# A change to a kernel

A Trainium2 kernel in Tile. Each change is traced through the code before it is run; then its result is given, and at the end why.

## The reference

~~~python
import math
import jax, jax.numpy as jnp
from jax import lax
import numpy as np
D_MODEL = 2048
BATCH = 1
SEQ = 2048
DEPTH = 1
D_MIX = D_MODEL
C_CONV = D_MIX // 2
HEAD_DIM = 64
N_HEADS = (D_MIX - C_CONV) // HEAD_DIM
N_KV = 2
GROUP = N_HEADS // N_KV
ATTN_W = N_HEADS * HEAD_DIM
KV_W = N_KV * HEAD_DIM
CONV_WIDTH = 31
WINDOW = 128
BLOCK = 128
LN_EPS = 1e-5
NEG_INF = -1e30
DEEPNORM_ALPHA = (2 * DEPTH) ** 0.25
DEEPNORM_BETA = (8 * DEPTH) ** -0.25
SPLIT_SIZES = (C_CONV, C_CONV, C_CONV, ATTN_W, KV_W, KV_W, ATTN_W)
D_IN = sum(SPLIT_SIZES)
SPLIT_POINTS = tuple(int(p) for p in np.cumsum(SPLIT_SIZES)[:-1])
kernel_name = "hybrid_conformer_conv_swa_sink_deepnorm"
def layer_norm(x, g, b):
    xf = x.astype(jnp.float32)
    mu = jnp.mean(xf, axis=-1, keepdims=True)
    var = jnp.mean(jnp.square(xf - mu), axis=-1, keepdims=True)
    y = (xf - mu) * lax.rsqrt(var + LN_EPS)
    return (y * g.astype(jnp.float32) + b.astype(jnp.float32)).astype(x.dtype)
def conformer_conv_branch(u_val, u_glu, conv_w, conv_b, ln_g, ln_b):
    h = u_val * jax.nn.sigmoid(u_glu)
    h = lax.conv_general_dilated(
        h, conv_w[:, None, :].astype(h.dtype), window_strides=(1,),
        padding=[(CONV_WIDTH - 1, 0)],
        dimension_numbers=("NWC", "WIO", "NWC"),
        feature_group_count=C_CONV) + conv_b
    h = layer_norm(h, ln_g, ln_b)
    return jax.nn.silu(h)
def swa_sink_attention(q, k, v, sinks):
    B, S, _ = q.shape
    nb = S // BLOCK
    q = q.reshape(B, nb, BLOCK, N_KV, GROUP, HEAD_DIM)
    k = k.reshape(B, nb, BLOCK, N_KV, HEAD_DIM)
    v = v.reshape(B, nb, BLOCK, N_KV, HEAD_DIM)
    pad = ((0, 0), (1, 0), (0, 0), (0, 0), (0, 0))
    kk = jnp.concatenate([jnp.pad(k, pad)[:, :-1], k], axis=2)
    vv = jnp.concatenate([jnp.pad(v, pad)[:, :-1], v], axis=2)
    scale = HEAD_DIM ** -0.5
    scores = jnp.einsum("bnqkgd,bnskd->bnkgqs", q, kk).astype(jnp.float32) * scale
    qi = jnp.arange(BLOCK)[:, None]
    si = jnp.arange(2 * BLOCK)[None, :]
    diff = qi + BLOCK - si
    band = (diff >= 0) & (diff < WINDOW)
    blk = jnp.arange(nb)[:, None, None]
    valid = band[None] & ((blk > 0) | (si >= BLOCK)[None])
    scores = jnp.where(valid[None, :, None, None], scores, NEG_INF)
    sink = sinks.astype(jnp.float32).reshape(1, 1, N_KV, GROUP, 1, 1)
    m = jnp.maximum(jnp.max(scores, axis=-1, keepdims=True), sink)
    p = jnp.exp(scores - m)
    denom = jnp.sum(p, axis=-1, keepdims=True) + jnp.exp(sink - m)
    probs = (p / denom).astype(vv.dtype)
    out = jnp.einsum("bnkgqs,bnskd->bnqkgd", probs, vv)
    return out.reshape(B, S, ATTN_W)
def hybrid_layer(x, w_in, b_in, conv_w, conv_b, conv_ln_g, conv_ln_b, sinks,
                 w_out, b_out, ln_g, ln_b):
    proj = jnp.einsum("bsd,de->bse", x, w_in) + b_in
    c_val, c_glu, c_gate, q, k, v, a_gate = jnp.split(proj, SPLIT_POINTS, axis=-1)
    y_conv = conformer_conv_branch(c_val, c_glu, conv_w, conv_b, conv_ln_g, conv_ln_b)
    y_conv = y_conv * jax.nn.silu(c_gate)
    y_attn = swa_sink_attention(q, k, v, sinks) * jax.nn.silu(a_gate)
    y = jnp.concatenate([y_conv, y_attn], axis=-1)
    y = jnp.einsum("bse,ed->bsd", y, w_out) + b_out
    return layer_norm(DEEPNORM_ALPHA * x + y, ln_g, ln_b)
def setup_inputs(seed: int = 0) -> dict:
    key = jax.random.key(seed)
    ks = jax.random.split(key, 12)
    f32 = jnp.float32
    x = jax.random.normal(ks[0], (BATCH, SEQ, D_MODEL), f32)
    w_in = jax.random.normal(ks[1], (DEPTH, D_MODEL, D_IN), f32) * D_MODEL ** -0.5
    b_in = jax.random.normal(ks[2], (DEPTH, D_IN), f32) * 0.02
    conv_w = jax.random.normal(ks[3], (DEPTH, CONV_WIDTH, C_CONV), f32) * CONV_WIDTH ** -0.5
    conv_b = jax.random.normal(ks[4], (DEPTH, C_CONV), f32) * 0.02
    conv_ln_g = 1.0 + 0.1 * jax.random.normal(ks[5], (DEPTH, C_CONV), f32)
    conv_ln_b = 0.02 * jax.random.normal(ks[6], (DEPTH, C_CONV), f32)
    sinks = 0.5 * jax.random.normal(ks[7], (DEPTH, N_HEADS), f32)
    w_out = (jax.random.normal(ks[8], (DEPTH, D_MIX, D_MODEL), f32)
             * D_MIX ** -0.5 * DEEPNORM_BETA)
    b_out = jax.random.normal(ks[9], (DEPTH, D_MODEL), f32) * 0.02
    ln_g = 1.0 + 0.1 * jax.random.normal(ks[10], (DEPTH, D_MODEL), f32)
    ln_b = 0.02 * jax.random.normal(ks[11], (DEPTH, D_MODEL), f32)
    return {"x": x, "w_in": w_in, "b_in": b_in, "conv_w": conv_w, "conv_b": conv_b,
            "conv_ln_g": conv_ln_g, "conv_ln_b": conv_ln_b, "sinks": sinks,
            "w_out": w_out, "b_out": b_out, "ln_g": ln_g, "ln_b": ln_b}
def reference(x, w_in, b_in, conv_w, conv_b, conv_ln_g, conv_ln_b, sinks,
              w_out, b_out, ln_g, ln_b):
    h = x
    for l in range(DEPTH):
        h = hybrid_layer(h, w_in[l], b_in[l], conv_w[l], conv_b[l], conv_ln_g[l],
                         conv_ln_b[l], sinks[l], w_out[l], b_out[l], ln_g[l], ln_b[l])
    return h
_drawn_inputs = setup_inputs
def setup_inputs(seed=0):
    import zlib
    import numpy as np
    out = dict(_drawn_inputs(seed))
    spreads = {}
    factors = {'b_in': 8.0,
     'conv_b': 8.0,
     'conv_ln_g': 3.658,
     'conv_ln_b': 8.0,
     'sinks': 8.0,
     'b_out': 3.325,
     'ln_b': 2.926}
    for name, (base, spread) in spreads.items():
        noise = np.random.default_rng([zlib.crc32(name.encode()), seed]).standard_normal(out[name].shape)
        drawn = base * np.exp(spread * noise) if base else spread * noise
        out[name] = __import__('jax').numpy.asarray(drawn.astype(out[name].dtype))
    for name, factor in factors.items():
        out[name] = (out[name] * factor).astype(out[name].dtype)
    return out
~~~

## The kernel

This version passes the check below. Parts that the changes do not touch are left out, as marked.

~~~python
from collections import deque
import concourse.bass as bass
import concourse.tile as tile
from concourse import mybir
from concourse.masks import make_identity, make_lower_triangular, make_upper_triangular
from concourse._compat import with_exitstack
F32 = mybir.dt.float32
F32R = mybir.dt.float32r
I32 = mybir.dt.int32
U32 = mybir.dt.uint32
AF = mybir.ActivationFunctionType
ALU = mybir.AluOpType
AX = mybir.AxisListType
P = 128
S = 2048
D = 2048
CC = 1024
NH = 16
HD = 64
TAPS = 31
EPS = 1e-5
ALPHA = 2.0 ** 0.25
NEG = -1e30
SC = 512
NCH = S // SC
# ... lines 26 to 41 stand in the diff
    nc = tc.nc
    V, A, G, T = nc.vector, nc.scalar, nc.gpsimd, nc.tensor
    ORDER = col_tiles()
    const = ctx.enter_context(tc.tile_pool(name="const", bufs=1))
    slots = ctx.enter_context(tc.tile_pool(name="slots", bufs=NSLOT))
    wraw = ctx.enter_context(tc.tile_pool(name="wraw", bufs=3))
    wspl = ctx.enter_context(tc.tile_pool(name="wspl", bufs=3))
    hpool = ctx.enter_context(tc.tile_pool(name="hpool", bufs=3))
    small = ctx.enter_context(tc.tile_pool(name="small", bufs=4))
    dram = ctx.enter_context(tc.tile_pool(name="dram", bufs=1, space=bass.MemoryType.DRAM))
# ... lines 52 to 54 left out
    ps_pt = ctx.enter_context(tc.tile_pool(name="ps_pt", bufs=1, space=bass.MemoryType.PSUM))
    ps_pv = ctx.enter_context(tc.tile_pool(name="ps_pv", bufs=1, space=bass.MemoryType.PSUM))
    queue = []
    def dma(out, in_):
        if queue:
            with tc.issue_after(queue.pop()):
                queue.append(nc.sync.dma_start(out=out, in_=in_).ins)
        else:
            queue.append(nc.sync.dma_start(out=out, in_=in_).ins)
    def slot(name, dt=F32):
        return slots.tile([P, 512], dt, tag="slot", name=name)
    def acc_bank(name):
        return ps_acc.tile([P, 512], F32, tag="acc", name=name)
    def cv_bank(name):
        return ps_cv.tile([P, 512], F32, tag="cv", name=name)
    def left_banks(name):
        return [f(f"{name}_{i}") for i, f in enumerate((acc_bank, acc_bank, cv_bank, cv_bank))]
    def score_banks(name):
        sc = ps_sc.tile([P, 2, 512], F32, tag="sc", name=f"{name}_s")
        return [sc[:, 0, :], sc[:, 1, :]]
    def right_banks(name):
        return score_banks(name) + [ps_pt.tile([P, 512], F32, tag="pt", name=f"{name}_t"),
                                    ps_pv.tile([P, 512], F32, tag="pv", name=f"{name}_v")]
    cst = const.tile([P, NCONST], F32, name="cst")
# ... lines 79 to 81 left out
    make_upper_triangular(nc, m_le, val=1.0, diag=True)
    m_gt = const.tile([P, P], F32, name="m_gt")
    make_lower_triangular(nc, m_gt, val=1.0, diag=False)
    m_jgt = const.tile([P, P], F32, name="m_jgt")
    make_upper_triangular(nc, m_jgt, val=1.0, diag=False)
    ones = const.tile([P, P], F32R, name="ones")
# ... lines 88 to 95 stand in the diff
        G.memset(t[:, 4 * P:5 * P].bitcast(F32), 0.0)
    for t in kl:
        G.memset(t.bitcast(F32), 0.0)
    vt = const.tile([P, 5, 2, P], F32R, name="vt")
    G.memset(vt.bitcast(F32), 0.0)
    def bc(t):
# ... lines 102 to 104 left out
    def copy(dst, src):
        A.activation(out=dst, in_=src, func=AF.Copy)
    def lo_part(eng, dst, src, hi):
        eng.tensor_tensor(out=dst, in0=src, in1=hi.bitcast(F32), op=ALU.subtract)
    def rsqrt_steps(v, y, tmp):
        st = [
            lambda: V.tensor_scalar(out=tmp.bitcast(I32), in0=v.bitcast(I32), scalar1=1, scalar2=None,
                                    op0=ALU.logical_shift_right),
            lambda: V.tensor_scalar(out=y.bitcast(I32), in0=tmp.bitcast(I32), scalar1=-1, scalar2=1597463007,
                                    op0=ALU.mult, op1=ALU.add),
        ]
        for _ in range(3):
            st += [
                lambda: V.tensor_tensor(out=tmp, in0=v, in1=y, op=ALU.mult),
                lambda: V.tensor_tensor(out=tmp, in0=tmp, in1=y, op=ALU.mult),
                lambda: V.tensor_scalar(out=tmp, in0=tmp, scalar1=-0.5, scalar2=1.5, op0=ALU.mult, op1=ALU.add),
                lambda: V.tensor_tensor(out=y, in0=y, in1=tmp, op=ALU.mult),
            ]
        return st
    def half_silu_parts(src, scale, bias, name):
        u, t = slot(name + "u"), slot(name + "t")
        A.activation(out=u, in_=src, func=AF.Identity, scale=scale, bias=bias)
        A.activation(out=t, in_=src, func=AF.Tanh, scale=scale, bias=bias)
        return u, t
    def silu_mul(dst, u, t):
        V.scalar_tensor_tensor(out=dst, in0=t, scalar=1.0, in1=u, op0=ALU.add, op1=ALU.mult)
    xraw = {}
    xs = {}
# ... lines 133 to 146 stand in the diff
        dma(out=cst, in_=consts)
        V.tensor_scalar(out=half[:, 0:42], in0=cst[:, O_BIN:O_BIN + 42], scalar1=0.5, scalar2=None, op0=ALU.mult)
        V.tensor_scalar(out=half[:, 42:58], in0=cst[:, O_CG:O_CG + 16], scalar1=0.5, scalar2=None, op0=ALU.mult)
        V.tensor_scalar(out=nsink, in0=cst[:, O_SK:O_SK + 16], scalar1=-1.0, scalar2=None, op0=ALU.mult)
    def load_x(c, k):
        t = xraw[c, k] = slot(f"xr{c}_{k}")
        dma(out=t, in_=xT[c, k])
    def split_x(c, k):
        t = xraw.pop((c, k))
        hi, lo = slot(f"xh{c}_{k}", F32R), slot(f"xl{c}_{k}", F32R)
# ... lines 157 to 193 stand in the diff
        lo_part(V, lo, src, hi)
    def mean_bcast(key, name):
        hi, lo = st.pop(key)
        ps = cv_bank(name)
        T.matmul(ps, ones, hi, start=True, stop=False)
        T.matmul(ps, ones, lo, start=False, stop=True)
        return ps
    def conv_mean(c):
        ps = mean_bcast("csplit", f"mu{c}")
        mu = slot(f"mus{c}")
# ... lines 204 to 210 stand in the diff
                if j == 0:
                    st["vsum"] = q
                else:
                    s = slot(f"vsum{c}_{j}")
                    G.tensor_tensor(out=s, in0=st["vsum"], in1=q, op=ALU.add)
# ... lines 216 to 238 stand in the diff
            for i in range(2):
                qs = st["q", 2 * r + i][kv]
                o = sc[:, kv * 2 + i, :]
                T.matmul(o, qs[:, b * P:(b + 1) * P], ks[kv][:, b * P:b * P + 256], start=True, stop=False)
                T.matmul(o, qs[:, b * P:(b + 1) * P], kl[kv][:, b * P:b * P + 256], start=False, stop=True)
        pr = slot(f"pr{c}_{r}_{b}")
        p3 = pr.rearrange("p (u j) -> p u j", u=4)
# ... lines 246 to 250 left out
        sm = small.tile([P, 5, 4], F32, tag="sm", name=f"sm{c}_{r}_{b}")
        V.tensor_reduce(out=sm[:, 0, :], in_=p3, op=ALU.max, axis=AX.X)
        V.scalar_tensor_tensor(out=sm[:, 1, :], in0=sm[:, 0, :], scalar=-(HD ** -0.5), in1=nsink[:, 4 * r:4 * r + 4],
                               op0=ALU.mult, op1=ALU.min)
        V.tensor_tensor(out=sm[:, 2, :], in0=sm[:, 1, :], in1=cst[:, O_SK + 4 * r:O_SK + 4 * r + 4], op=ALU.add)
        for u in range(4):
            A.activation(out=p3[:, u, :], in_=p3[:, u, :], func=AF.Exp, scale=HD ** -0.5, bias=sm[:, 1, u:u + 1],
                         accum_out=sm[:, 3, u:u + 1])
# ... lines 259 to 265 stand in the diff
        pt = ps_pt.tile([P, 4, P], F32, tag="pt", name=f"pt{c}_{r}_{b}")
        for u in range(4):
            T.transpose(out=pt[:, u, :], in_=pr[:, u * P:(u + 1) * P], identity=ident)
        res = []
        for n, m in (("c", m_le), ("u", m_gt)):
            raw = slot(f"pm{n}{c}_{r}_{b}")
            hi, lo = slot(f"ph{n}{c}_{r}_{b}", F32R), slot(f"pl{n}{c}_{r}_{b}", F32R)
# ... lines 273 to 277 left out
    def att_values(c, r, b):
        res = st.pop(("pm", r, b))
        pv = ps_pv.tile([P, 2, 256], F32, tag="pv", name=f"pv{c}_{r}_{b}")
        for kv in range(2):
            mv = slice(kv * 256, kv * 256 + 256)
            mm = []
            for n, (hi, lo) in enumerate(res):
                v = vt[:, b + 1 - n]
                mm.append((pv[:, kv, :], v[:, kv, :], hi[:, mv]))
                mm.append((pv[0:HD, kv, :], v[:, kv, 0:HD], lo[:, mv]))
            mm = [mm[0], mm[1], mm[3], mm[2]]
# ... lines 289 to 307 stand in the diff
            u = st["u"] = slot(f"gu{c}_{j}")
            A.activation(out=u, in_=ps, func=AF.Identity, scale=0.5, bias=bh)
# ... lines 310 to 320 stand in the diff
            for kv in range(2):
                rows = slice(kv * HD, (kv + 1) * HD)
                for dst in (rows, slice((1 - kv) * HD, (2 - kv) * HD)):
                    A.activation(out=ks[kv][dst, P:5 * P], in_=ps[rows], func=AF.Identity, bias=b1[rows])
                V.scalar_tensor_tensor(out=kl[kv][rows, P:5 * P], in0=ps[rows], scalar=b1[rows],
                                       in1=ks[kv][rows, P:5 * P].bitcast(F32), op0=ALU.add, op1=ALU.subtract)
        elif kind == "q":
            st["q", j] = [slot(f"q{kv}_{c}_{j}", F32R) for kv in range(2)]
            for kv in range(2):
                qs = st["q", j][kv]
                rows, other = slice(kv * HD, (kv + 1) * HD), slice((1 - kv) * HD, (2 - kv) * HD)
                A.activation(out=qs[rows], in_=ps[rows], func=AF.Identity, bias=b1[rows])
                V.scalar_tensor_tensor(out=qs[other], in0=ps[rows], scalar=b1[rows], in1=qs[rows].bitcast(F32),
                                       op0=ALU.add, op1=ALU.subtract)
        elif kind == "v":
            raw = slot(f"vraw{c}")
            A.activation(out=raw, in_=ps, func=AF.Identity, bias=b1)
            copy(vt[:, 0], vt[:, 4].bitcast(F32))
            pt = ps_pt.tile([P, 4, P], F32, tag="pt", name=f"vT{c}")
            for b in range(NB):
                T.transpose(out=pt[:, b, :], in_=raw[:, b * P:(b + 1) * P], identity=ident)
            for kv in range(2):
                src = pt[:, :, kv * HD:(kv + 1) * HD]
# ... lines 344 to 353 stand in the diff
        return t
    def load_xn(c, s, d):
        t = st["zx", c, s, d] = slot(f"xn{c}_{s}_{d}")
        r = c * SC + s * P
        dma(out=t, in_=x[r:r + P, d * 512:(d + 1) * 512])
    def scale_xn(c, s, d, bo):
        t = st["zx", c, s, d]
        V.scalar_tensor_tensor(out=t, in0=t, scalar=ALPHA, in1=bo, op0=ALU.mult, op1=ALU.add)
# ... lines 362 to 365 left out
        V.bn_stats(out=st["bn", c, s][:, d, :], in_=z)
# ... lines 367 to 373 left out
    def add(a, b):
        V.tensor_tensor(out=a, in0=a, in1=b, op=ALU.add)
    def evac_out(blk, i, dp, tp):
        ps = st["banks", dp][tp]
# ... lines 378 to 393 left out
        elif i == 4:
            add(st["zx", *c21], ps)
            z_done(*c21)
        elif i == 5:
            add(st["zx", *c12], ps)
            add(st["zx", *c22], ps)
# ... lines 400 to 458 stand in the diff
        w = small.tile([P, 4, 4], F32, tag="w", name=f"w{c}_{ss[0]}")
        for k, s in enumerate(ss):
            V.bn_aggr(out=mv[:, k, :], in_=st["bn", c, s])
        V.tensor_scalar(out=w[:, 0, 0:n], in0=mv[:, 0:n, 1], scalar1=EPS, scalar2=None, op0=ALU.add)
        for f in rsqrt_steps(w[:, 0, 0:n], w[:, 1, 0:n], w[:, 2, 0:n]):
            f()
# ... lines 465 to 471 left out
        V.scalar_tensor_tensor(out=z, in0=z, scalar=mean, in1=st["g", d], op0=ALU.subtract, op1=ALU.mult)
        V.scalar_tensor_tensor(out=z, in0=z, scalar=rstd, in1=st["b", d], op0=ALU.mult, op1=ALU.add)
    def store(c, s, d):
        r = c * SC + s * P
        dma(out=out[r:r + P, d * 512:(d + 1) * 512], in_=st.pop(("z", c, s, d)))
    def out_norm(c):
        units = [(d, s) for d in range(4) for s in range(4)]
        def first():
            norm_small(c, range(4))
            load_gb(c, 0)
            for d, s in units[:2]:
                load_z(c, s, d)
        def fin(n):
            def f():
                if n + 2 < 16:
                    d, s = units[n + 2]
                    load_z(c, s, d)
                if n < 16:
                    d, s = units[n]
                    if s == 0 and d < 3:
                        load_gb(c, d + 1)
                    norm_unit(c, s, d)
                if n >= 2:
                    d, s = units[n - 2]
# ... lines 496 to 511 stand in the diff
        whole = slice(0, 1024)
        if s[0] == "first":
            return [(whole, w_first[s[2]])]
        if s[0] == "in":
# ... lines 516 to 527 stand in the diff
        t = raws[n] = wraw.tile([P, 1024], F32, tag="raw", name=f"wr{n}")
        for cols, src in w_src(n):
            for i in range(parts):
                w = slice(i * 1024 // parts, (i + 1) * 1024 // parts) if parts > 1 else cols
# ... lines 532 to 541 stand in the diff
            dma(out=t.bitcast(F32), in_=lo_src(n))
    def split_w(n, parts=1):
        if n > TAIL or n in splits:
            return
        t = raws[n]
        hi = wspl.tile([P, 1024], F32R, tag="wh", name=f"wh{n}")
        lo = los[n] if has_lo(n) else wspl.tile([P, 1024], F32R, tag="wl", name=f"wl{n}")
# ... lines 549 to 554 left out
        splits[n] = ((hi[:, 0:512], hi[:, 512:1024]), (lo[:, 0:512], lo[:, 512:1024]))
    def tail_w(n):
        raw, hi, lo = ([slot(f"w{x}{n}_{i}", F32 if x == "r" else F32R) for i in range(2)] for x in "rhl")
        src = w_src(n)[0][1]
# ... lines 559 to 563 left out
        splits[n] = (hi, lo)
        def split():
            for r, h, l in zip(raw, hi, lo):
                copy(h, r)
                if not has_lo(n):
                    lo_part(G, l, r, h)
        st["tailw", n] = split
    att = {}
    def at(n, *what):
# ... lines 573 to 620 stand in the diff
        v, y, tmp, nmu = (w[:, k:k + 1] for k in range(4))
        mean = mv[:, 0:1]
        V.bn_aggr(out=mv, in_=st["bn", c, s])
        V.tensor_scalar(out=v, in0=mv[:, 1:2], scalar1=EPS, scalar2=None, op0=ALU.add)
        V.tensor_scalar(out=nmu, in0=mean, scalar1=-1.0, scalar2=None, op0=ALU.mult)
        for f in rsqrt_steps(v, y, tmp)[:2]:
# ... lines 627 to 631 left out
        V.scalar_tensor_tensor(out=tmp, in0=v, scalar=y, in1=y, op0=ALU.mult, op1=ALU.mult)
        V.tensor_scalar(out=nmu, in0=tmp, scalar1=0.375, scalar2=-1.25, op0=ALU.mult, op1=ALU.add)
        V.tensor_scalar(out=tmp, in0=tmp, scalar1=nmu, scalar2=1.875, op0=ALU.mult, op1=ALU.add)
        V.tensor_tensor(out=y, in0=y, in1=tmp, op=ALU.mult)
        V.scalar_tensor_tensor(out=tmp, in0=v, scalar=y, in1=y, op0=ALU.mult, op1=ALU.mult)
        V.tensor_scalar(out=tmp, in0=tmp, scalar1=-0.5, scalar2=1.5, op0=ALU.mult, op1=ALU.add)
        V.tensor_tensor(out=y, in0=y, in1=tmp, op=ALU.mult)
# ... lines 639 to 642 left out
        A.activation(out=z[3], in_=z[3], func=AF.Identity, scale=y)
        G.tensor_tensor(out=z[3], in0=z[3], in1=st["b", 3], op=ALU.add)
# ... lines 645 to 649 left out
    load_x(0, 1)
    list(w0)
    load_x(0, 2)
    load_x(0, 3)
    list(load_w(1))
    load_consts()
# ... lines 656 to 661 stand in the diff
        c = s[1]
        for when, f in later:
            if when <= n:
                f()
        later[:] = [x for x in later if x[0] > n]
        if c == 0 and s[0] == "first":
# ... lines 668 to 688 left out
        if s[0] in ("first", "last"):
            p = s[2]
            hi, lo = splits[n]
# ... lines 692 to 695 left out
            for t in range(4):
                for kk in range(2):
                    k = 2 * p + kk
                    xh, xl = xs[c, k]
                    if s[0] == "first":
                        h, l = (w[kk][:, t * P:(t + 1) * P] for w in (hi, lo))
                    else:
                        h, l = (w[t // 2][:, t % 2 * 256 + kk * P:t % 2 * 256 + kk * P + P] for w in (hi, lo))
                    mm3(st["acc"][t], h, l, xh, xl, k == 0, k == KT - 1)
            if p == 7 and s[0] == "first":
                for t in (2, 3, 1, 0):
# ... lines 707 to 716 stand in the diff
            if hf == 0:
                ps = acc_bank(f"in{c}_{t}")
            for k in range(8):
                xh, xl = xs[c, hf * 8 + k]
                cols = slice(k % 4 * P, (k % 4 + 1) * P)
# ... lines 722 to 730 stand in the diff
                if p == 0:
                    st["bo", d] = bcast_row(b_out, dp + d, f"bo{blk}_{i}_{dp}_{d}")
                else:
                    scale_xn(2 * blk + h, p - 1, dp + d, st["bo", d])
                load_xn(2 * blk + h, p, dp + d)
# ... lines 736 to 738 left out
            for f, *args in late:
                f(*args)
            late = []
            if p == 3 and not tail:
                late = [(scale_xn, 2 * blk + h, 3, dp + d, st["bo", d]) for h, d in NEW.get(i, ())]
# ... lines 744 to 756 stand in the diff
                st["tailw", n + 4]()
                if n == TAIL - 1:
# ... lines 759 to 765 stand in the diff
                    evac_out(blk, i, dp, tp)
                    tail_norm(3, tp)
        if n < TAIL:
            raws.pop(n, None)
            splits.pop(n, None)
            los.pop(n, None)
# ... lines 772 to 781 stand in the diff
def _layout(i):
    import numpy as np
    x = i["x"][0]
    xT = x.T.reshape(KT, P, NCH, SC).transpose(2, 0, 1, 3)
    def head_pair(base, j):
        return list(range(base + 64 * j, base + 64 * j + 64)) + list(range(base + 64 * (j + 8), base + 64 * (j + 8) + 64))
    start = {"cval": 0, "cglu": 1024, "cgate": 2048, "k": 4096, "v": 4224}
    cols = []
    for kind, j in col_tiles():
        if kind in ("q", "ag"):
# ... lines 792 to 794 left out
    cols = np.array(cols)
    w = i["w_in"][0][:, cols]
    w_first = w[:, :4 * P].reshape(8, 2, P, 4, P).transpose(0, 2, 1, 3, 4).reshape(8, P, 1024)
    w_in = w[:, 4 * P:].reshape(2, 8, P, 38, P).transpose(3, 0, 2, 1, 4).reshape(38, 2, P, 1024)
    rows = []
    for j in range(8):
        rows += head_pair(CC, j)
    rows = np.array(rows + list(range(CC)))
    w_out = i["w_out"][0][rows].reshape(8, 2, P, 4, 512).transpose(3, 0, 2, 1, 4).reshape(4, 8, P, 1024)
    sinks = i["sinks"][0]
    order = [2 * r + p + 8 * kv for r in range(4) for kv in range(2) for p in range(2)]
# ... lines 806 to 811 left out
        np.broadcast_to(sinks[order], (P, NH))], axis=1)
# ... lines 813 to 822 left out
    arrays, args = {}, []
# ... lines 824 to 832 left out
~~~

## The check

Each version is built for the chip and then run in the instruction-level simulator with its race detector on. The run must end, and the outputs must be finite and agree with the reference within bounds. A version can fail by a data race, a semaphore race, a deadlock, NaN or inf, wrong values, a read of memory that it has not written, or a refusal by the build. The simulator fills memory that was never written with NaN and refuses most reads of bytes that still belong to an earlier tile. Tile gives a tile its slot at its first write; tiles of one tag take their slots in the order in which the code first writes them, while other ready work may be reordered; a deadlock over slots is found when the kernel is built.

## Change 1, to the kernel above

~~~diff
--- before.py
+++ after.py
@@ -26,16 +26,15 @@
 NB = SC // P
 KT = D // P
 NSLOT = 69
-PRODS = (1, 2, 6, 5, 3, 7, 4)
+PRODS = {"gate": (1, 2, 5, 6, 3, 7, 4), "out": (1, 2, 6, 5, 3, 7, 4)}
 O_BIN, O_CW, O_CB, O_CG, O_CBE, O_SK = 0, 42, 42 + 248, 298, 306, 314
 NCONST = 330
 def col_tiles():
     order = [("k", 0), ("v", 0), ("cval", 0), ("cglu", 0)]
-    for r, convs in enumerate(((1, 2), (3,), (4, 5), (6, 7))):
-        order += [("ag", 2 * r), ("ag", 2 * r + 1), ("q", 2 * r), ("q", 2 * r + 1)]
-        for j in convs:
-            order += [("cval", j), ("cglu", j)]
-    order += [("cgate", j) for j in range(8)]
+    order += [("q", j) for j in range(4)] + [("cval", 1), ("cglu", 1)] + [("q", j) for j in range(4, 8)]
+    for j in range(2, 8):
+        order += [("cval", j), ("cglu", j)]
+    order += [("ag", j) for j in range(8)] + [("cgate", j) for j in range(8)]
     return order
 @with_exitstack
 def hybrid_layer_kernel(ctx, tc, x, xT, w_first, w_in, w_out, consts, b_out, ln_g, ln_b, out):
@@ -88,8 +87,6 @@
     G.memset(ones.bitcast(F32), 1.0 / CC)
     negc = const.tile([P, 1], F32, name="negc")
     G.memset(negc, NEG)
-    carry = const.tile([P, 8, 30], F32, name="carry")
-    G.memset(carry, 0.0)
     ks = [const.tile([P, 5 * P], F32R, name=f"ks{kv}") for kv in range(2)]
     kl = [const.tile([P, 5 * P], F32R, name=f"kl{kv}") for kv in range(2)]
     for t in ks:
@@ -133,14 +130,16 @@
     yr = {}
     yraw = {}
     yc = {}
-    bg = deque()
+    tq = deque()
+    cq = deque()
     later = []
     st = {}
     def run_bg(n):
-        for _ in range(min(n, len(bg))):
-            bg.popleft()()
-    def run_all():
-        run_bg(len(bg))
+        for _ in range(n):
+            if tq:
+                tq.popleft()()
+            else:
+                next(convs)
     half = const.tile([P, 42 + 16], F32, name="half")
     nsink = const.tile([P, 16], F32, name="nsink")
     def load_consts():
@@ -157,37 +156,44 @@
         copy(hi, t)
         lo_part(V, lo, t, hi)
         xs[c, k] = (hi, lo)
-    def conv_steps(c, j, h):
-        def wt(t):
-            return cst[:, O_CW + j * TAPS + t:O_CW + j * TAPS + t + 1]
-        r = {}
-        def first():
-            r[0] = cv_bank(f"cv0_{c}_{j}")
-            V.tensor_scalar(out=r[0], in0=h[:, 0:SC], scalar1=wt(0), scalar2=cst[:, O_CB + j:O_CB + j + 1],
-                            op0=ALU.mult, op1=ALU.add)
-        def second():
-            r[1] = cv_bank(f"cv1_{c}_{j}")
-            V.tensor_scalar(out=r[1], in0=h[:, 1:1 + SC], scalar1=wt(1), scalar2=None, op0=ALU.mult)
-        def tap(t):
-            def f():
-                a = r[t % 2]
-                o = a
-                if t == TAPS - 2:
-                    o = r["tmp"] = slot(f"cvt_{c}_{j}")
-                V.scalar_tensor_tensor(out=o, in0=h[:, t:t + SC], scalar=wt(t), in1=a, op0=ALU.mult, op1=ALU.add)
-            return f
-        def last():
-            a = st["conv", j] = slot(f"conv{c}_{j}")
-            V.tensor_tensor(out=a, in0=r["tmp"], in1=r[0], op=ALU.add)
-            if j == 0:
-                st["csum"] = a
-            else:
+    hd = [dram.tile([P, 30 + S], F32, tag=f"hd{j}", name=f"hd{j}") for j in range(8)]
+    def load_h(c, j):
+        h = hpool.tile([P, SC + 30], F32, tag="h", name=f"h{c}_{j}")
+        dma(out=h, in_=hd[j][:, c * SC:c * SC + SC + 30])
+        return h
+    def conv_pump():
+        ahead = None
+        while True:
+            if not (ahead or cq):
+                yield
+                continue
+            if not ahead:
+                ahead = (*cq[0], load_h(*cq.popleft()))
+                n = st["n"]
+                while st["n"] < n + 2:
+                    yield
+            c, j, h = ahead
+            ahead = (*cq[0], load_h(*cq.popleft())) if cq else None
+            acc = cv_bank(f"cv{c}_{j}")
+            a = st["conv", c, j] = slot(f"conv{c}_{j}")
+            for t in range(TAPS):
+                w, x_ = cst[:, O_CW + j * TAPS + t:O_CW + j * TAPS + t + 1], h[:, t:t + SC]
+                if t == 0:
+                    V.tensor_scalar(out=acc, in0=x_, scalar1=w, scalar2=cst[:, O_CB + j:O_CB + j + 1],
+                                    op0=ALU.mult, op1=ALU.add)
+                else:
+                    V.scalar_tensor_tensor(out=a if t == TAPS - 1 else acc, in0=x_, scalar=w, in1=acc,
+                                           op0=ALU.mult, op1=ALU.add)
+                yield
+            if j:
                 s = slot(f"csum{c}_{j}")
                 G.tensor_tensor(out=s, in0=st["csum"], in1=a, op=ALU.add)
-                st["csum"] = s
+                a = s
+            st["csum"] = a
             if j == 7:
-                split_sum("csplit", st["csum"], f"cs{c}")
-        return [first, second] + [tap(t) for t in range(2, TAPS)] + [last]
+                split_sum("csplit", a, f"cs{c}")
+                later.append((st["n"] + 3, lambda c=c: conv_mean(c)))
+    convs = conv_pump()
     def split_sum(key, src, name):
         hi, lo = st[key] = slot(name + "h", F32R), slot(name + "l", F32R)
         copy(hi, src)
@@ -204,7 +210,7 @@
         copy(mu, ps)
         def sub(j):
             def f():
-                a = st["conv", j]
+                a = st["conv", c, j]
                 V.tensor_tensor(out=a, in0=a, in1=mu, op=ALU.subtract)
                 q = slot(f"sq{c}_{j}")
                 A.activation(out=q, in_=a, func=AF.Square)
@@ -216,23 +222,23 @@
                     st["vsum"] = s
                 if j == 7:
                     split_sum("vsplit", st["vsum"], f"vs{c}")
+                    later.append((st["n"] + 3, lambda: conv_var(c)))
             return f
-        bg.extend(sub(j) for j in range(8))
+        tq.extend(sub(j) for j in range(8))
     def conv_var(c):
         ps = mean_bcast("vsplit", f"var{c}")
         v, y, tmp = slot(f"v{c}"), slot(f"rstd{c}"), slot(f"nt{c}")
         V.tensor_scalar(out=v, in0=ps, scalar1=EPS, scalar2=None, op0=ALU.add)
-        bg.extend(rsqrt_steps(v, y, tmp))
+        tq.extend(rsqrt_steps(v, y, tmp))
         def fin(j):
             def f():
-                a = st["conv", j]
+                a = st.pop(("conv", c, j))
                 V.tensor_tensor(out=a, in0=a, in1=y, op=ALU.mult)
                 u, t = half_silu_parts(a, half[:, 42 + j:43 + j], half[:, 50 + j:51 + j], f"cn{c}_{j}")
                 silu_mul(u, u, t)
-                V.tensor_tensor(out=u, in0=u, in1=st["gate", j], op=ALU.mult)
-                store_y(c, 8 + j, u)
+                store_later(od[c, 8 + j], u, 3)
             return f
-        st["fins"] = [fin(j) for j in range(8)]
+        tq.extend(fin(j) for j in range(8))
     def att_scores(c, r, b):
         sc = ps_sc.tile([P, 4, 256], F32, tag="sc", name=f"sc{c}_{r}_{b}")
         for kv in range(2):
@@ -259,7 +265,8 @@
         A.activation(out=sm[:, 4, :], in_=sm[:, 2, :], func=AF.Exp)
         V.tensor_tensor(out=sm[:, 3, :], in0=sm[:, 3, :], in1=sm[:, 4, :], op=ALU.add)
         V.reciprocal(out=sm[:, 0, :], in_=sm[:, 3, :])
-        V.tensor_tensor(out=p3, in0=p3, in1=sm[:, 0, :].unsqueeze(2).broadcast_to([P, 4, P]), op=ALU.mult)
+        for u in range(4):
+            A.activation(out=p3[:, u, :], in_=p3[:, u, :], func=AF.Copy, scale=sm[:, 0, u:u + 1])
         st["p", r, b] = pr
     def att_transpose(c, r, b):
         pr = st.pop(("p", r, b))
@@ -289,19 +296,20 @@
             for n, (o, l, m) in enumerate(mm):
                 T.matmul(o, l, m, start=(n == 0), stop=(n == len(mm) - 1))
         o = small.tile([P, 2, P], F32, tag="o", name=f"o{c}_{r}_{b}")
-        of = o.rearrange("p i q -> p (i q)")
         cols = slice(b * P, (b + 1) * P)
+        if b == 0:
+            for i in range(2):
+                yr[c, 2 * r + i] = slot(f"ya{c}_{2 * r + i}")
         for kv in range(2):
             rows, other = slice(kv * HD, (kv + 1) * HD), slice((1 - kv) * HD, (2 - kv) * HD)
-            copy(of[rows], pv[other, kv, :])
-            V.tensor_tensor(out=of[rows], in0=of[rows], in1=pv[rows, kv, :], op=ALU.add)
-        for i in range(2):
-            e = 2 * r + i
-            if b == 0:
-                yr[c, e] = slot(f"ya{c}_{e}")
-            V.tensor_tensor(out=yr[c, e][:, cols], in0=o[:, i, :], in1=st["ag", e][:, cols], op=ALU.mult)
-            if b == NB - 1:
-                store_y(c, e, yr.pop((c, e)))
+            copy(o[rows].rearrange("p i q -> p (i q)"), pv[other, kv, :])
+            for i in range(2):
+                V.tensor_tensor(out=yr[c, 2 * r + i][rows, cols], in0=o[rows, i, :],
+                                in1=pv[rows, kv, i * P:i * P + P], op=ALU.add)
+        if b == NB - 1:
+            for i in range(2):
+                e = 2 * r + i
+                store_later(od[c, e], yr.pop((c, e)), 3)
     def evac_in(c, t, kind, j, ps):
         b1, bh = bin_col(t), half[:, t:t + 1]
         if kind == "cval":
@@ -310,11 +318,10 @@
         elif kind == "cglu":
             g = slot(f"gt{c}_{j}")
             A.activation(out=g, in_=ps, func=AF.Tanh, scale=0.5, bias=bh)
-            h = hpool.tile([P, SC + 30], F32, tag="h", name=f"h{c}_{j}")
-            G.tensor_copy(out=h[:, 0:30], in_=carry[:, j, :])
-            silu_mul(h[:, 30:30 + SC], st["u"], g)
-            G.tensor_copy(out=carry[:, j, :], in_=h[:, SC:SC + 30])
-            bg.extend(conv_steps(c, j, h))
+            u = st["u"]
+            silu_mul(u, u, g)
+            store_later(hd[j][:, 30 + c * SC:30 + c * SC + SC], u)
+            later.append((st["n"] + 3, lambda: cq.append((c, j))))
         elif kind == "k":
             for t in (*ks, *kl):
                 copy(t[:, 0:P], t[:, 4 * P:5 * P].bitcast(F32))
@@ -344,10 +351,6 @@
                 hi, lo = vt[:, 1:5, kv, 0:HD], vt[:, 1:5, kv, HD:P]
                 copy(hi, src)
                 V.tensor_tensor(out=lo, in0=src, in1=hi.bitcast(F32), op=ALU.subtract)
-        else:
-            u, g = half_silu_parts(ps, 0.5, bh, f"{kind}{c}_{j}")
-            silu_mul(u, u, g)
-            st["ag" if kind == "ag" else "gate", j] = u
     def bcast_row(src, d, name):
         t = slot(name)
         dma(out=t, in_=src[d * 512:(d + 1) * 512].partition_broadcast(P))
@@ -400,59 +403,106 @@
         else:
             add(st["zx", *c12], ps)
             z_done(*c12)
+    def evac_gate(blk, i, dp, tp, ps):
+        j = dp * 4 + tp
+        if i in (1, 5):
+            t = st["U" if i == 1 else "W", j] = slot(f"g{i}_{blk}_{j}")
+            copy(t, ps)
+            return
+        u = st["U", j]
+        if i in (2, 3):
+            z = slot(f"g{i}_{blk}_{j}")
+            V.tensor_tensor(out=z, in0=u, in1=ps, op=ALU.add)
+            if i == 3:
+                add(z, st["W", j])
+            gate_done(2 * blk, 8 * (i == 3) + j, z)
+            return
+        add(u, ps)
+        if i == 7:
+            w = st.pop(("W", j))
+            add(w, u)
+            gate_done(2 * blk + 1, 8 + j, w)
+        elif i == 4:
+            gate_done(2 * blk + 1, j, st.pop(("U", j)))
+    def gate_done(c, e, z):
+        bh = half[:, 26 + e:27 + e]
+        t, o = slot(f"gt{c}_{e}"), slot(f"go{c}_{e}")
+        A.activation(out=t, in_=z, func=AF.Tanh, scale=0.5, bias=bh)
+        A.activation(out=z, in_=z, func=AF.Identity, scale=0.5, bias=bh)
+        dma(out=o, in_=od[c, e])
+        def f():
+            silu_mul(z, z, t)
+            V.tensor_tensor(out=z, in0=z, in1=o, op=ALU.mult)
+            store_y(c, e, z)
+        later.append((st["n"] + 1, f))
     NEW = {1: ((0, 0),), 6: ((0, 2),), 5: ((1, 2),), 7: ((1, 0),)}
     yd = {(c, e): dram.tile([P, 512], F32, tag=f"y{c}_{e}", name=f"yd{c}_{e}") for c in range(NCH) for e in range(16)}
+    od = {(c, e): dram.tile([P, 512], F32, tag=f"o{c}_{e}", name=f"od{c}_{e}") for c in range(NCH) for e in range(16)}
     zd = {}
     def store_later(dst, src, wait=2):
         later.append((st["n"] + wait, lambda: dma(out=dst, in_=src)))
     def store_y(c, e, t):
         store_later(yd[c, e], t, 3)
-    TAKES = {1: ((0, 0),), 2: ((0, 8),), 6: ((1, 0), (1, 8), (0, 0)), 7: ((0, 0), (1, 0)), 4: ((1, 8),),
-             5: ((1, 0), (1, 8)), 3: ((0, 8), (0, 0))}
-    def load_y(blk, i, k):
-        r = yraw[blk, i, k] = []
-        for h, e in TAKES[i]:
-            t = slot(f"yr{blk}_{i}_{k}_{len(r)}")
-            dma(out=t, in_=yd[2 * blk + h, e + k])
+    TAKES = {"out": {1: ((0, 0),), 2: ((0, 8),), 6: ((1, 0), (1, 8), (0, 0)), 7: ((0, 0), (1, 0)), 4: ((1, 8),),
+                     5: ((1, 0), (1, 8)), 3: ((0, 8), (0, 0))},
+             "gate": {1: ((0, 0),), 2: ((0, 8),), 5: ((1, 0), (1, 8)), 6: ((0, 0),), 3: ((0, 8),),
+                      7: ((0, 0), (1, 0)), 4: ((1, 8),)}}
+    OPS = {"out": {6: (ALU.add, ALU.subtract), 7: (ALU.subtract,), 5: (ALU.add,), 3: (ALU.add, ALU.subtract)},
+           "gate": {5: (ALU.add,), 6: (ALU.subtract,), 3: (ALU.subtract,), 7: (ALU.subtract,)}}
+    def load_y(what, blk, i, k):
+        r = yraw[what, blk, i, k] = []
+        for h, e in TAKES[what][i]:
+            t = slot(f"yr{what}{blk}_{i}_{k}_{len(r)}")
+            dma(out=t, in_=yd[2 * blk + h, e + k] if what == "out" else xT[2 * blk + h, e + k])
             r.append(t)
-    def gen_y(blk, i, k):
-        t, *more = yraw.pop((blk, i, k))
-        ops = {6: (ALU.add, ALU.subtract), 7: (ALU.subtract,), 5: (ALU.add,), 3: (ALU.add, ALU.subtract)}.get(i, ())
+    def gen_y(what, blk, i, k):
+        t, *more = yraw.pop((what, blk, i, k))
         if i == 3:
             more.append(st.pop(("S", k)))
-        for op, b in zip(ops, more):
+        if what == "gate" and i == 6:
+            t, more = st["S", k], [t]
+        for op, b in zip(OPS[what].get(i, ()), more):
             V.tensor_tensor(out=t, in0=t, in1=b, op=op)
         if i == 5:
             st["S", k] = t
-        hi, lo = yc[blk, i, k] = slot(f"yh{blk}_{i}_{k}", F32R), slot(f"yl{blk}_{i}_{k}", F32R)
+        hi, lo = yc[what, blk, i, k] = [slot(f"y{x}{what}{blk}_{i}_{k}", F32R) for x in "hl"]
         copy(hi, t)
         lo_part(V, lo, t, hi)
-    pieces = [(dp, p) for dp in range(2) for p in range(4)]
-    tsum = {(i, *q): dram.tile([P, 1024], F32, tag=f"T{i}_{q}", name=f"T{i}_{q[0]}_{q[1]}")
+    pieces = [(what, dp, p) for what in ("gate", "out") for dp in range(2) for p in range(4)]
+    tsum = {(i, *q): dram.tile([P, 1024], F32, tag=f"T{i}_{q}", name=f"T{i}_{q[0]}{q[1]}_{q[2]}")
             for i in (5, 6, 7, 4) for q in pieces}
-    olo = {(i, *q): dram.tile([P, 1024], F32, tag=f"O{i}_{q}", name=f"O{i}_{q[0]}_{q[1]}")
-           for i in range(1, 8) for q in pieces if q[1] % 2 == 0}
-    wlo = [dram.tile([P, 1024], F32, tag=f"wlo{n}", name=f"wlo{n}") for n in range(84)]
-    def tsum_load(dp, p, kk):
+    olo = {(i, *q): dram.tile([P, 1024], F32, tag=f"O{i}_{q}", name=f"O{i}_{q[0]}{q[1]}_{q[2]}")
+           for i in range(1, 8) for q in pieces if q[2] % 2 == 0}
+    wlo = [dram.tile([P, 1024], F32, tag=f"wlo{n}", name=f"wlo{n}") for n in range(52)]
+    def quarter(what, dp, p, a, b):
+        if what == "out":
+            return [(slice(0, 1024), w_out[dp + 2 * b, p + 4 * a])]
+        return [(slice(t * 256, t * 256 + 256), w_in[22 + 8 * b + 4 * dp + t, a][:, p * 256:p * 256 + 256])
+                for t in range(4)]
+    def tsum_load(what, dp, p, kk):
         w = slice(kk * 512, kk * 512 + 512)
-        b = st["tb", dp, p, kk] = [slot(f"tb{dp}_{p}_{kk}_{n}") for n in range(4)]
-        for t, (d, q) in zip(b, ((dp, p), (dp + 2, p), (dp, 4 + p), (dp + 2, 4 + p))):
-            dma(out=t, in_=w_out[d, q][:, w])
-    def tsum_part(dp, p, kk, i):
+        b = st["tb", what, dp, p, kk] = [slot(f"tb{what}{dp}_{p}_{kk}_{n}") for n in range(4)]
+        for t, (u, v) in zip(b, ((0, 0), (0, 1), (1, 0), (1, 1))):
+            for cols, src in quarter(what, dp, p, u, v):
+                if what == "out":
+                    dma(out=t, in_=src[:, w])
+                elif w.start <= cols.start < w.stop:
+                    dma(out=t[:, cols.start - w.start:cols.stop - w.start], in_=src)
+    def tsum_part(what, dp, p, kk, i):
         w = slice(kk * 512, kk * 512 + 512)
-        b11, b12, b21, b22 = st["tb", dp, p, kk]
+        b11, b12, b21, b22 = st["tb", what, dp, p, kk]
         t = {1: b11, 2: b21, 3: b22, 5: b11, 7: b12, 6: b22, 4: b21}[i]
         ab = {5: (b12, b11), 7: (b22, b12), 6: (b22, b11), 4: (b21, b22)}.get(i)
         if ab:
             G.tensor_tensor(out=t, in0=ab[0], in1=ab[1], op=ALU.subtract)
-            store_later(tsum[i, dp, p][:, w], t, 4)
+            store_later(tsum[i, what, dp, p][:, w], t, 4)
         if p % 2 == 0:
-            hi, lo = slot(f"th{dp}_{p}_{kk}_{i}", F32R), slot(f"tl{dp}_{p}_{kk}_{i}", F32R)
+            hi, lo = slot(f"th{what}{dp}_{p}_{kk}_{i}", F32R), slot(f"tl{what}{dp}_{p}_{kk}_{i}", F32R)
             copy(hi, t)
             lo_part(G, lo, t, hi)
-            store_later(olo[i, dp, p][:, w], lo.bitcast(F32), 4)
+            store_later(olo[i, what, dp, p][:, w], lo.bitcast(F32), 4)
         if i == 4:
-            st.pop(("tb", dp, p, kk))
+            st.pop(("tb", what, dp, p, kk))
     def norm_small(c, ss):
         n = len(ss)
         mv = small.tile([P, 4, 2], F32, tag="mv", name=f"mv{c}_{ss[0]}")
@@ -496,16 +546,17 @@
                     store(c, s, d)
             return f
         return [first] + [fin(n) for n in range(18)]
-    PER = 84
+    PER = 52
     steps = []
     for c in range(NCH):
         steps += [("first", c, p) for p in range(8)]
-        steps += [("in", c, t, *ORDER[t], hf) for t in range(4, 38) for hf in range(2)]
+        steps += [("in", c, t, *ORDER[t], hf) for t in range(4, 22) for hf in range(2)]
         steps += [("last", c, p) for p in range(8)]
     OUT0 = len(steps)
-    prods = [(blk, i) for blk in range(2) for i in PRODS]
-    steps += [("out", blk, i, dp, p) for blk, i in prods for dp in range(2) for p in range(4)]
+    prods = [(what, blk, i) for what in ("gate", "out") for blk in range(2) for i in PRODS[what]]
+    steps += [(*q, dp, p) for q in prods for dp in range(2) for p in range(4)]
     TAIL = len(steps) - 4
+    strassen = ("gate", "out")
     raws, splits, los = {}, {}, {}
     def w_src(n):
         s = steps[n]
@@ -516,12 +567,12 @@
             return [(whole, w_in[s[2] - 4, s[5]])]
         if s[0] == "last":
             p = s[2]
-            return [(slice(t * 256, t * 256 + 256), w_in[34 + t, p // 4][:, p % 4 * 256:p % 4 * 256 + 256])
+            return [(slice(t * 256, t * 256 + 256), w_in[18 + t, p // 4][:, p % 4 * 256:p % 4 * 256 + 256])
                     for t in range(4)]
-        _, _, i, dp, p = s
+        what, _, i, dp, p = s
         if i in (1, 2, 3):
-            return [(whole, w_out[dp + (2 if i == 3 else 0), p + (0 if i == 1 else 4)])]
-        return [(whole, tsum[i, dp, p])]
+            return quarter(what, dp, p, i != 1, i == 3)
+        return [(whole, tsum[i, what, dp, p])]
     def load_w(n, parts=1):
         if n >= len(steps) or n in raws or n > TAIL:
             return
@@ -532,10 +583,10 @@
                 dma(out=t[:, w], in_=src[:, w] if parts > 1 else src)
                 yield
     def has_lo(n):
-        return n >= PER and (steps[n][0] != "out" or steps[n][4] % 2 == 0)
+        return n >= PER and (steps[n][0] not in strassen or steps[n][4] % 2 == 0)
     def lo_src(n):
         s = steps[n]
-        return olo[s[2:]] if s[0] == "out" else wlo[n % PER]
+        return olo[s[2], s[0], s[3], s[4]] if s[0] in strassen else wlo[n % PER]
     def load_lo(n):
         if PER <= n <= TAIL and n not in los and has_lo(n):
             t = los[n] = wspl.tile([P, 1024], F32R, tag="wl", name=f"wl{n}")
@@ -573,48 +624,56 @@
         att.setdefault(n, []).append(what)
     for c in range(NCH):
         base = c * PER
-        for r in range(4):
-            t0 = base + 2 * ORDER.index(("q", 2 * r + 1)) + 3
-            gap = (4, 3, 4, 2)[r]
-            for b in range(NB):
-                for k, f in enumerate((att_scores, att_transpose, att_values)):
-                    at(t0 + gap * b + (0, 3, 6)[k], f, c, r, b)
-        at(base + 76, run_all)
-        at(base + 78, conv_mean, c)
-        at(base + 80, run_all)
-        at(base + 82, conv_var, c)
+        for m in range(16):
+            for k, f in enumerate((att_scores, att_transpose, att_values)):
+                at(base + 13 + 3 * m // 2 + (0, 3, 6)[k], f, c, m // 4, m % 4)
         for p in range(8):
             for k in (2 * p, 2 * p + 1):
                 if c + 1 < NCH:
-                    at(base + 77 + p, load_x, c + 1, k)
-                    at(base + 78 + p, split_x, c + 1, k)
+                    at(base + 45 + p, load_x, c + 1, k)
+                    at(base + 46 + p, split_x, c + 1, k)
                 elif p < 4:
-                    at(base + 78 + p, load_y, 0, PRODS[0], k)
-                    at(base + 79 + p, gen_y, 0, PRODS[0], k)
-    for j in range(16):
-        job = (j // 8, j // 2 % 4, j % 2)
-        n = PER + 10 + 14 * j
+                    at(base + 46 + p, load_y, *prods[0], k)
+                    at(base + 47 + p, gen_y, *prods[0], k)
+    for j in range(32):
+        job = (("gate", "out")[j // 16], j // 8 % 2, j // 2 % 4, j % 2)
+        n = 10 + 6 * j
         at(n, tsum_load, *job)
         for k, i in enumerate((1, 2, 3, 5, 7, 6, 4)):
-            at(n + 3 + k, tsum_part, *job, i)
-    for m, (blk, i) in enumerate(prods[1:]):
+            at(n + 2 + k // 2, tsum_part, *job, i)
+    for m, q in enumerate(prods[1:]):
         for k in range(8):
-            at(OUT0 + 8 * m + k - (k > 0), load_y, blk, i, k)
-            at(OUT0 + 8 * m + k, gen_y, blk, i, k)
+            at(OUT0 + 8 * m + k - (k > 0), load_y, *q, k)
+            at(OUT0 + 8 * m + k, gen_y, *q, k)
     ps = None
     def mm3(o, lh, ll, mh, ml, start, stop):
         T.matmul(o, lh, mh, start=start, stop=False)
         T.matmul(o, lh, ml, start=False, stop=False)
         T.matmul(o, ll, mh, start=False, stop=stop)
     def out_mm(n, tps):
-        _, blk, i, dp, p = steps[n]
+        what, blk, i, dp, p = steps[n]
         hi, lo = splits[n]
         for kk in range(2):
-            yh, yl = yc[blk, i, 2 * p + kk]
+            yh, yl = yc[what, blk, i, 2 * p + kk]
             for tp in tps:
                 cols = slice(tp * P, (tp + 1) * P)
                 mm3(st["banks", dp][tp], yh[:, cols], yl[:, cols], hi[kk], lo[kk],
                     p == 0 and kk == 0, p == 3 and kk == 1)
+    def gate_mm(n, tps):
+        what, blk, i, dp, p = steps[n]
+        for tp in tps:
+            for kk in range(2):
+                yh, yl = yc[what, blk, i, 2 * p + kk]
+                h, l = (w[tp // 2][:, tp % 2 * 256 + kk * P:tp % 2 * 256 + kk * P + P] for w in splits[n])
+                mm3(st["banks", dp][tp], h, l, yh, yl, p == 0 and kk == 0, p == 3 and kk == 1)
+    def gate_banks(name):
+        n = st["turn"] = (st.get("turn", -1) + 1) % 3
+        def side(k):
+            return (score_banks(f"{name}{k}") if k == 0 else
+                    [ps_pt.tile([P, 512], F32, tag="pt", name=f"{name}_t"),
+                     ps_pv.tile([P, 512], F32, tag="pv", name=f"{name}_v")] if k == 1 else
+                    [acc_bank(f"{name}_{i}") for i in range(2)])
+        return side((0, 2, 1)[n]) + side((1, 0, 2)[n])
     def tail_norm(c, s):
         mv = small.tile([P, 2], F32, tag="tmv", name=f"tmv{s}")
         w = small.tile([P, 4], F32, tag="tw", name=f"tw{s}")
@@ -656,6 +715,10 @@
     split_x(0, 0)
     split_w(0, 2)
     split_x(0, 1)
+    zero = small.tile([P, 30], F32, tag="zero", name="zero", bufs=1)
+    G.memset(zero, 0.0)
+    for j in range(8):
+        dma(out=hd[j][:, 0:30], in_=zero)
     late = []
     for n, s in enumerate(steps):
         st["n"] = n
@@ -707,10 +770,8 @@
                     evac_in(c, t, *ORDER[t], st["acc"][t])
             elif p == 7:
                 for t in range(4):
-                    evac_in(c, 38 + t, *ORDER[38 + t], st["acc"][t])
-                run_all()
-                bg.extend(st["fins"])
-            run_bg(2)
+                    evac_in(c, 22 + t, *ORDER[22 + t], st["acc"][t])
+            run_bg(5)
         elif s[0] == "in":
             _, c, t, kind, j, hf = s
             hi, lo = splits[n]
@@ -722,9 +783,24 @@
                 mm3(ps, hi[k // 4][:, cols], lo[k // 4][:, cols], xh, xl, hf == 0 and k == 0, hf == 1 and k == 7)
             if hf == 1:
                 evac_in(c, t, kind, j, ps)
-            run_bg(5)
+            run_bg(4 if 13 <= n % PER < 42 else 5)
+        elif s[0] == "gate":
+            _, blk, i, dp, p = s
+            if p == 0:
+                st["banks", dp] = gate_banks(f"gate{blk}_{i}_{dp}")
+            gate_mm(n, range(4))
+            for f, *args in late:
+                f(*args)
+            late = []
+            if p == 3:
+                for tp in range(2):
+                    evac_gate(blk, i, dp, tp, st["banks", dp][tp])
+                late = [(evac_gate, blk, i, dp, tp, st["banks", dp][tp]) for tp in (2, 3)]
+            run_bg(3)
         else:
             _, blk, i, dp, p = s
+            if i == 1 and dp == 0 and p == 0 and blk == 0:
+                assert not cq and not tq
             if p == 0:
                 st["banks", dp] = (left_banks if dp else right_banks)(f"out{blk}_{i}_{dp}")
             for h, d in NEW.get(i, ()):
@@ -744,13 +820,13 @@
                 late += [(evac_out, blk, i, dp, tp) for tp in range(4)]
             if dp == 0 and p == 0:
                 if i == 7:
-                    bg.extend(out_norm(2 * blk))
+                    tq.extend(out_norm(2 * blk))
                 elif i == 1 and blk == 1:
-                    bg.extend(out_norm(1))
+                    tq.extend(out_norm(1))
             if i == 4 and dp == 0:
                 for q in range(2):
                     add(st["zx", 2 * blk + 1, p, q], st.pop(("U", q, p)))
-            run_bg(3 if blk == 1 and i == 4 or len(bg) > 20 else 1)
+            run_bg(3 if blk == 1 and i == 4 or len(tq) > 20 else 1)
             if TAIL - 6 <= n < TAIL - 3:
                 tail_w(n + 7)
             if TAIL - 3 <= n < TAIL:
@@ -759,7 +835,7 @@
                     for d in range(4):
                         load_gb(3, d)
             if n == len(steps) - 1:
-                run_all()
+                run_bg(len(tq))
                 for tp in range(4):
                     for m in range(TAIL, TAIL + 4):
                         out_mm(m, (tp,))
@@ -772,10 +848,10 @@
             if s[0] == "last":
                 for kk in range(2):
                     xs.pop((c, 2 * s[2] + kk))
-            elif s[0] == "out" and dp:
+            elif s[0] in strassen and dp:
                 for kk in range(2):
-                    yc.pop((blk, i, 2 * p + kk))
-    run_bg(len(bg))
+                    yc.pop((s[0], blk, i, 2 * p + kk))
+    run_bg(len(tq))
     for _, f in later:
         f()
 _ARRAYS = ["x", "xT", "w_first", "w_in", "w_out", "consts", "b_out", "ln_g", "ln_b"]
~~~

### Trace

1. Hunks in order.
- Constants: `PRODS` becomes a dict. `col_tiles` moves `ag` to tiles 26..33, so that `ag` and `cgate` fill tiles 26..41.
- `carry` goes. `bg` splits into `tq` and a generator `convs`, and `run_bg(n)` takes n units.
- `conv_steps` becomes `conv_pump`: DRAM tiles `hd`, one cv bank and 31 taps per conv. `conv_mean` and `conv_var` are now scheduled through `later`.
- `fin` stores to `od[c, 8 + j]`, and the attention values store to `od[c, e]`.
- The probability scaling moves to the scalar engine.
- `evac_gate`, `gate_done`, `gate_banks` and `gate_mm` add a second Strassen pass for the gates. `TAKES`, `OPS`, `load_y`, `gen_y`, `tsum` and `olo` are keyed by pass.
- `PER` goes from 84 to 52. The schedule and the `run_bg` rates change, and an assert is added at the start of out.

2. Tile indices. `ORDER` has 4+4+2+4+12 = 26 entries before `ag`. The "in" steps cover t = 4..21 and "last" covers 22..25, reading `w_in[18 + t]`; 22-4 = 18, so it agrees. The gate reads `w_in[22 + 8*b + 4*dp + t]`, which is tile 26+e, and the bias is `half[:, 26+e]`. These match.

3. Is `hd` written before `load_h`? cglu at step n stores at n+2 (`store_later` with wait=2), and `cq.append` runs at n+3. Columns 0..29 come from `zero` before the loop. For c > 0 the 30 halo columns are the tail of chunk c-1's store, which is earlier. In every case the write is traced first.

4. Gate banks. Turn 0 uses (score, pt/pv), turn 1 (acc, score), turn 2 (pt/pv, acc). The first pair is evacuated at p==3, the second after the next step's matmuls. Turn 1's score pair was evacuated at once, and turn 2's pt/pv pair was evacuated late in turn 1. The rotation never needs a bank whose reader is still to be traced.
At gate to out, turn 27 % 3 = 0 leaves pt/pv late while `right_banks` asks for pt/pv. The position of the matmul is in lines left out. The late `add(u, ps)` does not depend on the out matmuls, so it can be scheduled while they wait, and no cycle shows.

5. Changing `later` while iterating: `f` in `gate_done` appends an entry with a later due step. The loop visits it, finds it not due, and the filter keeps it. The lambdas capture function parameters or `c=c`, so their values hold.

6. Scaling: `A.activation(... func=AF.Copy, scale=sm[:, 0, u:u + 1])` has a [P,1] scale. The Trainium skill's ScalarE page allows per-partition pointer operands there. The values written to `yr` read one PSUM input and one SBUF input on the same rows, which is legal.

7. Is `od` written before `gate_done` reads it? This rests on the pump's pace.
Units per chunk: first 8*5 = 40; steps 8..12 give 25; steps 13..41 give 29*4 = 116; 42 and 43 give 10; last gives 40. The sum is 231, so 924 over four chunks. The gate steps start at OUT0 = 4*52 = 208 and give 3 each, 112 steps.
Work: 32 convs * 31 taps = 992. Each chunk also has 8 `sub`, 2+12 = 14 `rsqrt_steps` and 8 `fin` = 30.

8. Idle units in chunk 0.
- cglu 0 is evacuated at step 7 and is in `cq` at 10. The wait `st["n"] < n + 2` puts the first tap at 12. Lost: 12*5 = 60.
- Conv 0 takes 5 at step 12, 24 in 13..18 and 2 at 19. cglu 1 (t=9, step 8+2*5+1 = 19) is in `cq` at 22 and starts at 24. Lost: 2+16 = 18.
- Conv 1 takes 28 in 24..30 and 3 at 31. cglu 2 (t=15, step 31) arrives at 34 and starts at 36. Lost: 1+16 = 17.
- Conv 2 takes 24 in 36..41, 5 at 42 and 2 at 43. `ahead` was empty at its start, because cglu 3 arrives at 38. The load is at 43 and the start at 45. Lost: 3+5 = 8.
The total is 103. Conv 3 starts at 45 with conv 4 ahead (arrived at 42). Conv 5 arrives at 46 and conv 6 at 54, both in time. In chunk 1, j=0 arrives at 62 and is needed near 78. The backlog then persists, so nothing more is lost.

9. End of chunk 3. Its last tap is unit 992 + 3*30 + 103 = 1185. The code after it, `later.append((st["n"] + 3, ... conv_mean(c)))`, runs in unit 1186. 1186-924 = 262, and 262/3 puts it in gate step index 87, n = 295.
`conv_mean(3)` runs at 298. Its eight subs take 3, 3, 2 at 298, 299, 300. The last sub schedules `conv_var` at 303. Then 14 rsqrt units and `fin(0)` fill 303..307 (15 units). `fin(1..3)` run at 308, `fin(4..6)` at 309 and `fin(7)` at 310. `store_later(od[c, 8 + j], u, 3)` makes the writes: `od[3,8]` at 310, `od[3,9..11]` at 311, `od[3,12..14]` at 312, `od[3,15]` at 313.

10. The reader. Block 1 of the gate starts at 208+56 = 264. In `(1, 2, 5, 6, 3, 7, 4)` product 7 is at index 5, so it covers 304..311. At dp=0, p=3, n = 307, `evac_gate` runs for tp 0 and 1. Under `i == 7` it calls `gate_done(2 * blk + 1, 8 + j, w)`, that is `gate_done(3, 8, ...)`, then 9. That issues `dma(out=o, in_=od[c, e])` at once. The write of `od[3,8]` is traced only at step 310 and `od[3,9]` at 311. Each `od` tile has its own tag and a single write, so nothing wrote those bytes before.

11. Could something order the read after the write? Tile derives dependencies from traced order, so a later write to a tile read earlier is at best a write-after-read. `dma` chains the queue in the same order through `issue_after`. The gap is three steps for e = 8 and 9. e = 10 and 11 are read at 308 and written at 311; e = 12 and 13 are read at 311 and written at 312. No line closes it. The assert `not cq and not tq` passes, since `tq` drains at 310, before 320, and it does not check this pairing.

12. Other chunks. Chunk 2's work ends near unit 937, early in the gate pass, and is read at product 3 of block 1, from step 299. Chunks 0 and 1 finish before the gate. Attention stores finish within each chunk. Only chunk 3's conv rows are late.

13. Forecast: index maps, bank rotation and the `hd` halo hold. The certain fault on every schedule is `gate_done(3, 8..)` reading `od[3, 8..]` before any write exists. It should surface first as a read of never-written memory; the NaN carried into y would be its consequence.

Verdict before the run: it reads memory that it has not written, or goes out of bounds (chance of passing: 7 in 100).

### Result

The version produced NaN or inf.

~~~text
NonfiniteError: od3_8_253 has 65536 nan elements, 100%
~~~

## Trying a fix

Steps 9 and 10 found this: `od3_8_253` is `od[3, 8]`, and its 65536 NaN elements are all 128 × 512, never written. `run_bg(3)` in the gate branch must finish chunk 3 before product 7; a higher rate moves all eight rows without holding gate tiles longer.

~~~diff
--- before.py
+++ after.py
@@ -797,5 +797,5 @@
                     evac_gate(blk, i, dp, tp, st["banks", dp][tp])
                 late = [(evac_gate, blk, i, dp, tp, st["banks", dp][tp]) for tp in (2, 3)]
-            run_bg(3)
+            run_bg(4)
         else:
             _, blk, i, dp, p = s
~~~

At four units, the 262 remaining units end near step 273. `conv_mean(3)` runs at 276, `conv_var(3)` at 280, the fins over 283 to 285, and the last `od` store is traced at 288, before the first read at 307. Chunk 3's normalisation now overlaps block 1's products 2 and 5; a rough count gives about 61 of 69 slots. Values in the gate pass, which the NaN hid, remain the main risk. Chance of passing: 77 in 100.

The patched version passed the check.

The run bears out the order that the try recounts and finds no deadlock over slots; it checked neither the count of 61 slots, a guess resting partly on left-out lines, nor a chip. "never written" holds only up to that read: the code does store the tile, later in the trace. The patch cures the fault by pace alone and gives up no printed part of the change. Still, `assert not cq and not tq` does not check this pairing; a check in `gate_done` would.

## Why change 1 failed

Tile takes dependencies from traced order, so a tile's only write must be traced before its read. Before the change no DRAM tile stood between: `evac_in` set `st["gate", j]`, `run_all()` emptied the queue, and `bg.extend(st["fins"])` came after, so `fin` read gates already traced.

A chip would be harmed too (not run): leftover DRAM contents would multiply the gate.

The trace in hindsight. The forecast was right on the fault, and steps 9 and 10 decided it. Step 13 expected a report of a read of never-written memory, with the NaN following in y; the message instead names NaN in `od[3, 8]` itself.

Step 11 is false in "The gap is three steps for e = 8 and 9". e = 9 is read at 307 and written at 311, a gap of four. It also omits e = 15, read at 312 and written at 313; of the eight rows only e = 14 is in time.

Step 12's "near unit 937" leaves out the waits. Chunk 2's `fin` calls end at unit 955, n = 218, still well before 299.

Step 4 leaned on left-out lines for the gate-to-out change. The patched version's pass, with the same banks, settles that doubt in the simulator.

To carry over. When background work is paced by a count per step and its consumer sits at a fixed step, count the units, idle ones and `later` delays included, to each DRAM tile's store, and check that this store is traced before the first read of that same tile.
